# A change to a kernel

A Trainium2 kernel in raw Bass. Each change is traced through the code before it is run; then its result is given, and at the end why.

## The inputs

From the reference program:

~~~python
D_MODEL = 1024
BATCH = 1
SEQ = 512
DEPTH = 1
N_META = 16
BLOCK_Q = 128
EPS = 1e-6
NEG_INF = -1e30
SSM_WIDTH = D_MODEL // 2
SSM_GROUP = 16
SSM_GROUPS = SSM_WIDTH // SSM_GROUP
SSM_STATE = 64
DT_MIN = 1e-3
DT_MAX = 1e-1
ATT_HEADS = 4
QK_DIM = 64
V_DIM = 2 * QK_DIM
ATT_WIDTH = ATT_HEADS * V_DIM
QK_COLS = ATT_HEADS * 2 * QK_DIM
IN_COLS = SSM_WIDTH + 2 * QK_COLS + ATT_WIDTH + 2 * D_MODEL
SPLITS = (SSM_WIDTH,
          SSM_WIDTH + QK_COLS,
          SSM_WIDTH + 2 * QK_COLS,
          SSM_WIDTH + 2 * QK_COLS + ATT_WIDTH,
          SSM_WIDTH + 2 * QK_COLS + ATT_WIDTH + D_MODEL)
D_FF = ((8 * D_MODEL // 3 + 127) // 128) * 128
CONV_W = 3
DEPTH_2 = 2
CHUNK = 64
D_MIX = D_MODEL
GROUP_W = D_MIX // 4
NORM_EPS = 1e-6
MASK_VALUE = -1e30
GATE_FLOOR = 1e-20
A_KERNEL = 31
B_HEADS = 4
B_DK = GROUP_W // B_HEADS
B_DV = GROUP_W // B_HEADS
C_HEADS = 4
C_HEADDIM = GROUP_W // C_HEADS
C_GROUPS = 2
C_STATE = 128
C_CONV = 4
D_HEADS = 4
D_Q_RANK = 256
def setup_inputs(seed=0):
    out = dict(first_inputs(seed))
    for name, value in second_inputs(seed + 1).items():
        if name != "x":
            out[name + "_2"] = value
    return out
def setup_inputs(seed=0):
    import zlib
    import numpy as np
    out = dict(_drawn_inputs(seed))
    spreads = {}
    factors = {'ssm_a_re': 8.0,
     'ssm_a_im': 2.803,
     'ssm_log_dt': 2.808,
     'ssm_b_re': 3.942,
     'ssm_b_im': 3.935,
     'ssm_c_re': 3.981,
     'ssm_c_im': 3.941,
     'ssm_glu_b': 8.0,
     'q_norm_g': 4.218,
     'k_norm_g': 4.335,
     'subln_g': 3.981,
     'conv_b': 6.959,
     'post_norm_g_2': 3.042,
     'a_dw_b_2': 4.817,
     'a_ln_g_2': 8.0,
     'a_ln_b_2': 8.0,
     'a_pw_b_2': 5.95,
     'b_norm_g_2': 6.365,
     'c_norm_g_2': 3.848,
     'd_qa_g_2': 8.0,
     'd_kva_g_2': 8.0}
    for name, (base, spread) in spreads.items():
        noise = np.random.default_rng([zlib.crc32(name.encode()), seed]).standard_normal(out[name].shape)
        drawn = base * np.exp(spread * noise) if base else spread * noise
        out[name] = jnp.asarray(drawn.astype(out[name].dtype))
    for name, factor in factors.items():
        out[name] = (out[name] * factor).astype(out[name].dtype)
    return out
~~~

## The kernel

This version passes the check below. Parts that the changes do not touch are left out, as marked.

~~~python
from contextlib import ExitStack
import numpy as np
import concourse.bass as bass
from concourse import mybir
F32 = mybir.dt.float32
I32 = mybir.dt.int32
ACT = mybir.ActivationFunctionType
ALU = mybir.AluOpType
AX = mybir.AxisListType
P = 128
D = 1024
KD = D // P
NMETA = 16
SEQ = 512
T = SEQ + NMETA
H = T // 2
WSLOTS = 4
# ... lines 18 to 20 left out
NPROJ = 28
HEADS = 4
LAM_INIT = 0.8 - 0.6
TILES = [(0, NMETA)] + [(NMETA + P * i, P) for i in range(4)]
LAG = 16
NBLK = SEQ // LAG
# ... lines 27 to 35 left out
CONSTS = [("ident", P), ("ones", P), ("pair64", P), ("mult", 28), ("rot", P), ("dist", T), ("mlamask", SEQ), ("causal", P),
          ("blk8", 8), ("negslope", HEADS + 1), ("invf", 1), ("sgn", 1), ("sel4", 4 * P), ("keep", SEQ)]
def columns(table):
    at, out = 0, {}
# ... lines 40 to 45 left out
CC, NCC = columns(CONSTS)
PHASE1 = ["u0", "u1", "u2", "u3", "q0", "q1", "nq0", "q2", "nq1", "q3", "nq2", "k0", "nq3", "tr0", "tr1", "tr2", "tr3",
# ... lines 48 to 56 left out
class Tally:
    def __init__(self, who, eng, sems):
        self.who, self.eng, self.sems, self.base = who, eng, sems, {}
    def __call__(self, name, add=1):
        self.base[name] = self.base.get(name, 0) + add
        return self.now(name)
    def now(self, name):
        return self.sems[name], self.base.get(name, 0)
def build(nc, a, out):
    with ExitStack() as ctx:
        def sb(name, shape, dt=F32):
            return ctx.enter_context(nc.sbuf_tensor(name, shape, dt))
        SEMS = {}
        def sem(name):
            SEMS[name] = ctx.enter_context(nc.semaphore(name))
            return SEMS[name]
        PS = [ctx.enter_context(nc.psum_tensor(f"PS{p}", [P, 2, 512], F32)) for p in range(4)]
        for p in range(4):
            sem(f"act_full{p}")
            sem(f"dve_full{p}")
            sem(f"free{p}")
        for k in range(KD):
            sem(f"x_in{k}")
# ... lines 80 to 86 stand in the diff
                     "mix_ready", "h_ready", "ffa", "ffc", "ffg", "x2_ready", "hid_done", "small_in", "lb_arg", "lb_th", "b_th",
                     "a_th", "b_kh", "b_m", "b_e", "b_t", "b_acc", "b_tok", "b_ve", "b_us", "b_s", "b_sq", "b_root", "a_ca", "a_xc",
                     "a_sq", "a_root", "a_x", "a_xt", "a_h", "gate_th", "qgz", "c_cx", "c_th", "c_x", "c_dtabs", "c_dtln", "c_dt",
                     "c_acb", "c_bt", "c_wd", "c_we", "c_wx", "c_d", "c_de", "c_cme", "c_hs", "c_sc", "c_yc", "c_sq", "c_root",
                     "d_sq", "d_root", "d_n", "d_qe", "d_trig_arg", "d_trig", "d_q", "d_v", "d_sc", "d_ex", "d_wt", "d_o", "y_ready",
                     "yo", "y_sq", "pos_in", "qst", "b_acc2"):
            sem(name)
        ring = sb("ring", [P, WSLOTS, 1024])
        X = sb("X", [P, KD, T])
        HN = sb("HN", [P, KD, T])
        R = sb("R", [P, T])
        PJ = sb("PJ", [P, NPROJ, T])
        V = sb("V", [P, 5, 512])
        par1 = sb("params1", [P, NV1])
        cst = sb("consts", [P, NCC])
        SC = sb("SC", [P, NSC])
        def c(name, lo=0, n=None, rows=P):
            s, e = CC[name]
            return cst[0:rows, s + lo:e if n is None else s + lo + n]
        def v1(name, k=0, n=1):
            return par1[:, V1[name][0] + k:V1[name][0] + k + n]
        at = [0]
# ... lines 109 to 129 left out
        POS = sb("POS", [P, SEQ], I32)
        COS = sb("COS", [P, SEQ])
        SIN = sb("SIN", [P, SEQ])
# ... lines 133 to 137 left out
        gate_room = PJ[:].rearrange("p a b -> p (a b)")[:, 12 * T:28 * T]
# ... lines 139 to 144 left out
        at[0] = 0
        QS = cut(T)
        KS = cut(T)
        SX = cut(3 * 2 * T, 3, 2, T)
        WC = cut(2 * T, 2, T)
        JK = cut(P)
        WT = cut(5 * P, 5, P)
# ... lines 152 to 158 left out
        at[0] = 0
        JK2 = cut(T)
        at[0] = 0
        TH = cut(4 * T, 4, T)
        at[0] = 0
# ... lines 164 to 168 left out
        hid = PJ[:].rearrange("p a b -> p (a b)")[:, 0:NFF * SEQ].rearrange("p (a b) -> p a b", a=NFF)
        PJ2 = PJ[:].rearrange("p a b -> p (a b)")[:, 0:NPROJ * SEQ].rearrange("p (a b) -> p a b", a=NPROJ)
        HNf = HN[:].rearrange("p a b -> p (a b)")
        XK = X[:, :, NMETA:T]
# ... lines 173 to 176 left out
        at[0] = 0
# ... lines 178 to 205 left out
        at[0] = 0
# ... lines 207 to 223 left out
        at[0] = 0
        at[0] = 6 * 512
# ... lines 226 to 241 left out
        def ps(p):
            return PS[p][:].rearrange("p a b -> p (a b)")
        def halves(p, rows=P):
            return PS[p][0:rows, :, 0:H]
        def two(ap):
            return ap.rearrange("p (a b) -> p a b", a=2)
        block = ctx.enter_context(nc.Block())
        @block.sync
        def _(sp):
            n = Tally("sp", sp, SEMS)
            head = 3 * P + 28
            sp.dma_start(cst[:, 0:head], a["cst"][:, 0:head]).then_inc(SEMS["ones_in"], 16)
            sp.dma_start(par1[:, :], a["par1"]).then_inc(SEMS["par_in"], 16)
# ... lines 255 to 257 left out
            def load(k):
                if k >= WSLOTS:
                    sp.wait_ge(*n(f"w_free{k % WSLOTS}"))
                sp.dma_start(ring[:, k % WSLOTS, :], w[k]).then_inc(SEMS[f"w_ready{k % WSLOTS}"], 16)
# ... lines 262 to 266 left out
            sp.dma_start(cst[:, head:], a["cst"][:, head:]).then_inc(SEMS["cst_in"], 16)
# ... lines 268 to 270 left out
            sp.wait_ge(SEMS["qk_n"], 1)
# ... lines 272 to 275 left out
            for t in range(KD):
                sp.wait_ge(SEMS["x2_ready"], LAYERS * KD + t + 1)
                sp.dma_start(out[t], XK[:, t, :]).then_inc(SEMS["out_done"], 16)
            sp.wait_ge(SEMS["out_done"], 16 * KD)
        @block.tensor
        def _(pe):
# ... lines 282 to 285 left out
            def put(p, counted=True):
                pe.wait_ge(*n.now(f"free{p}"))
                if counted:
                    n.base[f"free{p}"] = n.base.get(f"free{p}", 0) + 1
            def slot(k):
                pe.wait_ge(*n(f"w_ready{k}", 16))
            def freed(ins, k):
                ins.then_inc(SEMS[f"w_free{k}"], 1)
# ... lines 294 to 303 left out
            def chunk_in(b):
                s, value = n.now("hn_ready")
                pe.wait_ge(s, value - (KD - 1 - b))
            pe.wait_ge(SEMS["ones_in"], 16)
            norm_sum()
            def proj(k, p, first=False):
                slot(k % 4)
                put(p)
                for h in range(2):
                    for b in range(KD):
                        if first and h == 0:
                            chunk_in(b)
                        ins = mm(PS[p][:, h, 0:H], ring[:, k % 4, b * P:b * P + P], HN[:, b, h * H:h * H + H],
                                 start=(b == 0), stop=(b == KD - 1))
                        if h == 0 and b == 0:
                            freed(ins, (k - 1) % 4)
                ins.then_inc(SEMS[f"act_full{p}"], 1)
            def sumsq(name):
# ... lines 322 to 324 left out
                for h in range(2):
                    ins = mm(PS[p][:, h, 0:H], c("pair64"), R[:, h * H:h * H + H], start=True, stop=True)
                ins.then_inc(SEMS[f"act_full{p}"], 1)
            def cols132(p, i):
                return PS[p][:, i // 2, (i % 2) * NB4:(i % 2) * NB4 + NB4]
            def s5_out(a):
                p = BANK[f"y{a}"]
                pe.wait_ge(*n("s5_s"))
                put(p)
                for i in range(4):
                    k = 4 * i + a
                    mm(cols132(p, i), TOEP[:, k, :], SU[:, a, i, :], start=True, stop=False)
                    mm(cols132(p, i), S5C[:, 0, k, 32:160], SS[:, 0, i, 0:NB4], start=False, stop=False)
                    ins = mm(cols132(p, i), S5C[:, 1, k, 32:160], SS[:, 1, i, 0:NB4], start=False, stop=True)
                ins.then_inc(SEMS[f"act_full{p}"], 1)
            for j in range(4):
                proj(j, BANK[f"u{j}"], j == 0)
            proj(4, BANK["q0"])
            for j in (1, 2, 3):
                proj(4 + j, BANK[f"q{j}"])
                sumsq(f"nq{j - 1}")
            proj(8, BANK["k0"])
# ... lines 347 to 349 left out
            for g in range(4):
                p = BANK[f"tr{g}"]
                put(p)
                for x in range(8):
                    ins = nc.tensor.transpose(ps(p)[:, x * P:x * P + P], BB[:, g // 2, 8 * (g % 2) + x, :], c("ident"))
                ins.then_inc(SEMS[f"act_full{p}"], 1)
            proj(9, BANK["k1"])
# ... lines 357 to 359 left out
            for g in range(2):
# ... lines 361 to 367 left out
                ins.then_inc(SEMS[f"act_full{p}"], 1)
            pe.wait_ge(*n("s5_bt"))
            for a_ in range(4):
                for r in range(2):
# ... lines 372 to 375 left out
                    ins.then_inc(SEMS[f"act_full{p}"], 1)
            proj(10, BANK["k2"])
            sumsq("nk1")
            proj(11, BANK["k3"])
            sumsq("nk2")
            for p in range(3):
                put(p)
            for b in range(KD):
                if b % 2 == 0:
                    slot(b // 2)
                for t, (q0, rows) in enumerate(TILES):
                    ins = mm(PS[t // 2][0:rows, t % 2, :], HN[:, b, q0:q0 + rows],
                             ring[:, b // 2, (b % 2) * 512:(b % 2) * 512 + 512], start=(b == 0), stop=(b == KD - 1))
                    if b % 2 == 0 and t == 0:
                        freed(ins, (b // 2 - 1) % 4)
                    if b == KD - 1 and t in (1, 3, 4):
                        ins.then_inc(SEMS[f"act_full{t // 2}"], 1)
                if b == 0:
                    sumsq("nk3")
                if b == 1:
                    pe.wait_ge(*n("toep"))
                    s5_out(0)
# ... lines 398 to 417 stand in the diff
                pe.wait_ge(*n("w_comb"))
# ... lines 419 to 426 stand in the diff
                pe.wait_ge(*n("wt_ready"))
                put(1)
                for b in range(t + 1):
                    ins = mm(PS[1][0:rows, 0, 0:P], WT[:, b, 0:rows], V[:, b, bass.ds(h * P, P)],
                             start=(b == 0), stop=(b == t))
                ins.then_inc(SEMS["act_full1"], 1)
            n("wt_ready", 2)
            pe.wait_ge(SEMS["cst_in"], 16)
            pe.wait_ge(*n("qk_n"))
# ... lines 436 to 458 stand in the diff
                for t, (q0, rows) in enumerate(TILES):
                    ins = nc.tensor.transpose(ps(h)[:, t * P:t * P + rows], OR[0:rows, h * 5 + t, :], c("ident", 0, rows, rows))
                ins.then_inc(SEMS[f"act_full{h}"], 1)
            pe.wait_ge(*n("ys_gelu"))
            for m in range(4):
                if m % 2 == 0:
                    slot(m // 2)
                put(m, False)
                for h in range(2):
                    for b in range(4):
                        w0 = (m % 2) * 512 + b * P
                        ins = mm(PS[m][:, h, 0:H], ring[:, m // 2, w0:w0 + P], PJ[:, b, h * H:h * H + H],
                                 start=(b == 0), stop=(b == 3))
                        if m % 2 == 0 and h == 0 and b == 0:
                            freed(ins, (m // 2 - 1) % 4)
                ins.then_inc(SEMS[f"act_full{m}"], 1)
            pe.wait_ge(*n("ys_ready"))
            for i in range(2):
                for k in range(WSLOTS):
                    s = (2 + k) % 4
                    slot(s)
                    for x in range(2):
                        p = 2 * (k % 2) + x
                        put(p)
                        for h in range(2):
                            for b in range(4):
                                src = PJ[:, (8 + b) if x == 0 else (4 + b), h * H:h * H + H]
                                ins = mm(PS[p][:, h, 0:H], ring[:, s, (4 * x + b) * P:(4 * x + b) * P + P], src,
                                         start=(b == 0), stop=(b == 3))
                                if x == 0 and h == 0 and b == 0:
                                    freed(ins, (s - 1) % 4)
                        ins.then_inc(SEMS[f"dve_full{p}"], 1)
            pe.wait_ge(*n("mix_ready"))
            for i in range(2):
                for k in range(WSLOTS):
                    s = (2 + k) % 4
                    slot(s)
                    put(k)
                    for h in range(2):
                        for b in range(KD):
                            ins = mm(PS[k][:, h, 0:H], ring[:, s, b * P:b * P + P], PJ[:, 12 + b, h * H:h * H + H],
                                     start=(b == 0), stop=(b == KD - 1))
                            if h == 0 and b == 0:
                                freed(ins, (s - 1) % 4)
                    ins.then_inc(SEMS[f"dve_full{k}"], 1)
            norm_sum()
            for i in range(NFF // 2):
                for k in range(WSLOTS):
                    s = (2 + k) % 4
                    slot(s)
                    put(k)
                    for h in range(2 if k % 2 == 0 else 1):
                        for b in range(KD):
                            dst = PS[k][:, h, 0:257] if k % 2 == 0 else PS[k][:, 0, :]
                            src = HN[:, b, 14 + 257 * h:271 + 257 * h] if k % 2 == 0 else HN[:, b, NMETA:T]
                            if k == 0 and h == 0:
                                chunk_in(b)
                            ins = mm(dst, ring[:, s, b * P:b * P + P], src, start=(b == 0), stop=(b == KD - 1))
                            if h == 0 and b == 0:
                                freed(ins, (s - 1) % 4)
                    ins.then_inc(SEMS[f"act_full{k}" if k % 2 == 0 else f"dve_full{k}"], 1)
# ... lines 520 to 522 left out
            def down(s, k, start=False, stop=False):
                slot(s)
                for m in range(KD):
                    ins = mm(PS[m // 2][:, m % 2, :], ring[:, s, m * P:m * P + P], hid[:, k, :], start=start, stop=stop)
                    if m == 0:
                        freed(ins, (s - 1) % 4)
                    if stop and m % 2 == 1:
                        ins.then_inc(SEMS[f"dve_full{m // 2}"], 1)
# ... lines 531 to 537 left out
            for l in range(LAYERS):
                norm_sum(0, 1, 512)
                def project(k, p, first=False):
                    slot(k)
                    put(p)
                    for b in range(KD):
                        if first:
                            chunk_in(b)
                        ins = mm(PS[p][:, 0, :], ring[:, k, b * P:b * P + P], HN[:, b, 0:SEQ], start=(b == 0), stop=(b == KD - 1))
                        if b == 0:
                            freed(ins, (k - 1) % 4)
                    ins.then_inc(SEMS[f"act_full{p}"], 1)
                def gate(g, p):
                    project(g % WSLOTS, p)
# ... lines 552 to 556 left out
                for i in range(2):
                    for k in range(8):
# ... lines 559 to 565 left out
                        ins.then_inc(SEMS[f"dve_full{p}"], 1)
# ... lines 567 to 571 left out
                        ins = nc.tensor.transpose(ps(0)[:, o:o + P], KH[:, cc, t * P:t * P + P], c("ident"))
# ... lines 573 to 577 left out
                        ins = nc.tensor.transpose(ps(1)[:, o:o + P], PJ2[:, 4 + cc, t * P:t * P + P], c("ident"))
# ... lines 579 to 581 left out
                for t in range(4):
# ... lines 583 to 589 left out
                    ins.then_inc(SEMS[f"act_full{p}"], 1)
# ... lines 591 to 636 left out
                for h in range(HEADS):
# ... lines 638 to 645 left out
                    ins.then_inc(SEMS[f"act_full{p}"], 1)
                pe.wait_ge(*n("c_dt"))
                for g in range(2):
# ... lines 649 to 651 left out
                    ins.then_inc(SEMS[f"act_full{2 + g}"], 1)
# ... lines 653 to 663 left out
                        ins = nc.tensor.transpose(ps(1)[:, o:o + P], PJ2[:, 10 + cc, t * P:t * P + P], c("ident"))
# ... lines 665 to 669 left out
                        ins = nc.tensor.transpose(ps(0)[:, o:o + P], PJ2[:, 12 + cc, t * P:t * P + P], c("ident"))
# ... lines 671 to 676 left out
                ins.then_inc(SEMS["dve_full3"], 1)
# ... lines 678 to 691 left out
                ins.then_inc(SEMS["dve_full2"], 1)
# ... lines 693 to 709 left out
                def d_score(h, t):
                    p = 2 + t % 2
                    put(p)
                    mm(PS[p][:, 0, 0:t * P + P], QST[0:QKR, t * P:t * P + P], KF[0:QKR, h, 0:t * P + P],
                       start=True, stop=True).then_inc(SEMS[f"dve_full{p}"], 1)
# ... lines 715 to 718 left out
                        ins = nc.tensor.transpose(PS[0][:, t % 2, b * P:b * P + P], SD[:, t, b * P:b * P + P], c("ident"))
# ... lines 720 to 755 left out
                        ins = nc.tensor.transpose(PS[0][:, cc, t * P:t * P + P], OD[:, t, cc * P:cc * P + P], c("ident"))
                ins.then_inc(SEMS["dve_full0"], 1)
                pe.wait_ge(*n("y_ready"))
                for i in range(2):
                    for k in range(WSLOTS):
# ... lines 761 to 766 left out
                        ins.then_inc(SEMS[f"act_full{k}"], 1)
# ... lines 768 to 773 left out
        def _(act):
            n = Tally("act", act, SEMS)
            af = nc.scalar.activation
            def step(ins):
                ins.then_inc(SEMS["act_step"], 1)
                act.wait_ge(*n("act_step"))
            def mark(name):
                act.drain().then_inc(SEMS[name], 1)
            act.wait_ge(SEMS["eps_ready"], 1)
            def norm(src, ready, nb=2, width=H):
                for k in range(KD):
                    ready(k)
                    af(HN[:, k, 0:nb * width], src[:, k, :], ACT.Square).then_inc(SEMS["sq_ready"], 1)
                root(nb, width)
            def root(nb=2, width=H):
                act.wait_ge(*n("act_full0"))
                af(R[:, 0:nb * width].rearrange("p (a b) -> p a b", a=nb), PS[0][:, 0:nb, 0:width], ACT.Sqrt,
                   bias=epsc[:, 0:1], scale=1.0 / D).then_inc(SEMS["rms_root"], 1)
            act.wait_ge(SEMS["par_in"], 16)
            af(s5c[:, 0, :], par1[:, V1["ldt"][0]:V1["ldt"][1]], ACT.Exp).then_inc(SEMS["s5_dt"], 1)
# ... lines 794 to 799 left out
            step(act.drain())
            af(DK.rearrange("p a (i n) -> p a i n", i=4),
               MG[:, :, 4].rearrange("p (i a) -> p a i", a=4).unsqueeze(3).broadcast_to([P, 4, 4, NB4]),
               ACT.Copy).then_inc(SEMS["dk"], 1)
            def evac1(name, dst):
                p = BANK[name]
                act.wait_ge(*n(f"act_full{p}"))
                af(two(PJ[:, dst, :]), halves(p), ACT.Copy).then_inc(SEMS[f"free{p}"], 1)
            def square(dst):
                step(act.drain())
                af(R[:, :], PJ[:, dst, :], ACT.Square).then_inc(SEMS["qk_sq"], 1)
            def sqroot(name, j):
                p = BANK[name]
                act.wait_ge(*n(f"act_full{p}"))
                af(two(RT[:, j, :]), halves(p), ACT.Sqrt, bias=epsc[:, 0:1], scale=1.0 / 64).then_inc(SEMS[f"free{p}"], 1)
                mark("qk_root")
            def blocks4(a):
                for s_ in range(4):
                    af(SU[32 * s_:32 * s_ + 32, a, :, :], PJ[32 * a:32 * a + 32, 0:4, 3 - s_::4], ACT.Copy)
# ... lines 819 to 821 left out
            for r in range(2):
                ins = af(BB[:, r, :, 0:32], RAW[:, r, :, :], ACT.Copy)
# ... lines 824 to 826 left out
            step(act.drain())
            blocks4(0)
            blocks4(1)
            evac1("q0", 4)
# ... lines 831 to 837 left out
            evac1("k0", 8)
# ... lines 839 to 841 left out
            for g in range(4):
                p = BANK[f"tr{g}"]
                act.wait_ge(*n(f"act_full{p}"))
                af(SBT[:, g // 2, 8 * (g % 2):8 * (g % 2) + 8, :].rearrange("p k n -> p (k n)"), ps(p), ACT.Copy)\
                    .then_inc(SEMS[f"free{p}"], 1)
# ... lines 847 to 851 left out
            for g in range(2):
                p = BANK[f"km{g}"]
                act.wait_ge(*n(f"act_full{p}"))
                for s_ in range(4):
                    ins = af(TOEP[32 * s_:32 * s_ + 32, 8 * g:8 * g + 8, 96 - 32 * s_:P],
                             ps(p)[0:32, :].rearrange("p (k n) -> p k n", k=8)[:, :, 0:32 * s_ + 32], ACT.Copy)
                ins.then_inc(SEMS[f"free{p}"], 1)
            mark("toep_k")
            for a_ in range(4):
                for r in range(2):
                    p = BANK[f"x{a_}{'ri'[r]}"]
                    act.wait_ge(*n(f"act_full{p}"))
                    af(two(XS[:, a_, r, :]), halves(p), ACT.Copy).then_inc(SEMS[f"free{p}"], 1)
# ... lines 865 to 871 left out
            sqroot("nk3", 7)
            def s5_y(a):
                p = BANK[f"y{a}"]
                act.wait_ge(*n(f"act_full{p}"))
                act.sem_inc(SEMS["s5_s_free"], 1)
                for t in range(4):
                    ins = af(PJ[32 * a:32 * a + 32, 0:4, t::4].rearrange("p (i j) n -> p i j n", i=2),
                             PS[p][32 * t:32 * t + 32, :, 0:2 * NB4].rearrange("p i (j n) -> p i j n", j=2), ACT.Copy)
                ins.then_inc(SEMS[f"free{p}"], 1)
            s5_y(0)
            s5_y(1)
            act.wait_ge(*n("v_zero"))
            for t, (q0, rows) in enumerate(TILES):
                if t % 2 == 0:
                    act.wait_ge(*n(f"act_full{t // 2}"))
                ins = af(V[0:rows, t, :], PS[t // 2][0:rows, t % 2, :], ACT.Copy)
                if t in (1, 3, 4):
# ... lines 889 to 905 stand in the diff
                for j in range(2):
                    x = SX[0:rows, t % 3, j, 0:q0 + rows]
                    col = 2 * (t % 3) + j
                    af(x, x, ACT.Exp, bias=st[0:rows, MX + col:MX + col + 1], accum_out=st[0:rows, SM + col:SM + col + 1])
                mark("ex_ready")
            def turned(t):
# ... lines 912 to 919 stand in the diff
                rs = st[0:rows, RC5 + 2 * t:RC5 + 2 * t + 1]
                af(JK[0:rows, 0:P], PS[1][0:rows, 0, 0:P], ACT.Square, scale=rs, accum_out=st[0:rows, bass.ds(h * 5 + (OS + t), 1)])
# ... lines 922 to 951 stand in the diff
                af(PJ[:, h + 4, NMETA:T], ps(h)[:, P:P + SEQ], ACT.Copy, scale=lamc[:, 6:7]).then_inc(SEMS[f"free{h}"], 1)
            for m in range(4):
                act.wait_ge(*n(f"act_full{m}"))
                af(two(TH[:, m, :]), halves(m), ACT.Tanh, scale=0.5, bias=glub2[:, m:m + 1]).then_inc(SEMS["glu_th"], 1)
            for i in range(2):
                for k in range(WSLOTS):
                    act.wait_ge(*n("h_ready"))
                    af(HN[:, i * 4 + k, :], X[:, i * 4 + k, :], ACT.Square).then_inc(SEMS["sq_ready"], 1)
            root()
            for i in range(NFF // 2):
                for m in range(2):
                    act.wait_ge(*n(f"act_full{2 * m}"))
                    af(FA[:, :].rearrange("p (a b) -> p a b", a=2), PS[2 * m][:, :, 0:257], ACT.Copy).then_inc(SEMS["ffa"], 1)
                    act.wait_ge(*n("ffc"))
                    af(GL[:, :], CV[:, :], ACT.Gelu_apprx_tanh).then_inc(SEMS["ffg"], 1)
            act.wait_ge(*n("d_trig_arg"))
            af(COS[:, :], COS[:, :], ACT.Sin)
            af(SIN[:, :], SIN[:, :], ACT.Sin).then_inc(SEMS["d_trig"], 1)
            for l in range(LAYERS):
                norm(XK, lambda k: act.wait_ge(*n("x2_ready")), 1, 512)
                def evac(dst, p):
                    act.wait_ge(*n(f"act_full{p}"))
                    af(dst, PS[p][:, 0, :], ACT.Copy).then_inc(SEMS[f"free{p}"], 1)
# ... lines 975 to 977 left out
                step(act.drain())
                act.wait_ge(*n("lb_arg"))
                af(LB[:, 4:6], LB[:, 4:6], ACT.Tanh, scale=0.5).then_inc(SEMS["lb_th"], 1)
                af(PJ2[:, 0:2, :], PJ2[:, 0:2, :], ACT.Tanh, scale=0.5).then_inc(SEMS["b_th"], 1)
                for k in range(WSLOTS):
                    evac(PJ2[:, 8 + k, :], k)
                step(act.drain())
                af(PJ2[:, 8:10, :], PJ2[:, 8:10, :], ACT.Tanh, scale=0.5).then_inc(SEMS["a_th"], 1)
# ... lines 986 to 988 left out
                step(act.drain())
                act.wait_ge(*n("act_full0"))
                af(KHT.rearrange("p a b -> p (a b)"), ps(0), ACT.Copy).then_inc(SEMS["free0"], 1)
                act.wait_ge(*n("act_full1"))
                af(VT.rearrange("p a b -> p (a b)"), ps(1), ACT.Copy).then_inc(SEMS["free1"], 1)
# ... lines 994 to 996 left out
                for t in range(4):
                    p = 2 + t % 2
                    act.wait_ge(*n(f"act_full{p}"))
                    for cc in range(2):
                        us = (US0, US1)[cc].rearrange("p (v i) -> p i v", i=NBLK)
                        ins = af(us[:, 8 * t:8 * t + 8, :], PS[p][:, cc, :].rearrange("p (i v) -> p i v", i=8), ACT.Copy)
                    ins.then_inc(SEMS[f"free{p}"], 1)
# ... lines 1004 to 1009 left out
                af(RD[:, 0, :], PS[0][:, 0, :], ACT.Sqrt, bias=epsc[:, 0:1], scale=1.0 / 256)
                af(RD[:, 1, :], PS[0][:, 1, :], ACT.Sqrt, bias=epsc[:, 0:1], scale=1.0 / P).then_inc(SEMS["free0"], 1)
# ... lines 1012 to 1015 left out
                step(act.drain())
                act.wait_ge(*n("b_s"))
                af(FREE[0], PJ2[:, 22:26, :], ACT.Tanh, scale=0.5).then_inc(SEMS["gate_th"], 1)
# ... lines 1019 to 1021 left out
                af(RA, PS[1][:, 1, :], ACT.Sqrt, bias=epsc[:, 1:2], scale=1.0 / 256).then_inc(SEMS["a_root"], 1)
                act.wait_ge(*n("act_full2"))
                af(RB[:, :, :], PS[2][:, :, :], ACT.Sqrt, bias=epsc[:, 0:1], scale=1.0 / 64).then_inc(SEMS["b_root"], 1)
                act.wait_ge(*n("a_x"))
                af(SQA[:, :, :], CA[:, :, :], ACT.Tanh, scale=0.5).then_inc(SEMS["a_xt"], 1)
# ... lines 1027 to 1029 left out
                step(af(DD[0:4, 0, :], DD[0:4, 0, :], ACT.Exp, scale=-1.0))
# ... lines 1031 to 1035 left out
                af(KRR[rr, :], PS[0][rr, 0, :], ACT.Copy).then_inc(SEMS["free0"], 1)
                def query(h):
                    p = 2 + h % 2
                    act.wait_ge(*n(f"act_full{p}"))
                    af(QF[0:QKR, h, :], PS[p][0:QKR, 0, :], ACT.Copy, scale=QKR ** -0.5)
                    af(QR[rr, h, :], PS[p][rr, 1, :], ACT.Copy, scale=QKR ** -0.5).then_inc(SEMS[f"free{p}"], 1)
                query(0)
                query(1)
                step(act.drain())
# ... lines 1045 to 1048 left out
                af(PJ2[:, 10:16, :], CX[:, :, :], ACT.Tanh).then_inc(SEMS["c_th"], 1)
# ... lines 1050 to 1052 left out
                for g in range(2):
                    act.wait_ge(*n(f"act_full{2 + g}"))
                    af(EAB[:, 2 * g:2 * g + 2, :], PS[2 + g][:, :, :], ACT.Exp)
                    af(ACB[:, 2 * g:2 * g + 2, :], PS[2 + g][:, :, :], ACT.Copy).then_inc(SEMS[f"free{2 + g}"], 1)
                act.wait_ge(*n("act_full0"))
                af(COL.rearrange("p a b -> p (a b)"), ps(0)[:, 0:32], ACT.Copy).then_inc(SEMS["free0"], 1)
                mark("c_acb")
                act.wait_ge(*n("act_full0"))
                af(BT.rearrange("p a b -> p (a b)"), ps(0), ACT.Copy).then_inc(SEMS["free0"], 1)
                mark("c_bt")
                for g in range(2):
                    act.wait_ge(*n("act_full0"))
                    af(KF[0:64, 2 * g:2 * g + 2, :], PS[0][0:64, :, :], ACT.Copy).then_inc(SEMS["free0"], 1)
# ... lines 1066 to 1070 left out
                af(VD.rearrange("p a b -> p (a b)"), ps(1), ACT.Copy).then_inc(SEMS["free1"], 1)
                mark("d_v")
                def d_queries(h):
                    af(QST[0:QKR, :], QF[0:QKR, h, :], ACT.Copy).then_inc(SEMS["qst"], 1)
# ... lines 1075 to 1091 left out
                af(RC[:, :, :], PS[1][:, :, :], ACT.Sqrt, bias=epsc[:, 0:1], scale=1.0 / P).then_inc(SEMS["free1"], 1)
# ... lines 1093 to 1103 left out
                for i in range(2):
                    for k in range(WSLOTS):
                        act.wait_ge(*n(f"act_full{k}"))
                        af(PJ2[:, i * 4 + k, :], PS[k][:, 0, :], ACT.Square).then_inc(SEMS["y_sq"], 1)
                        af(HNY[:, i * 4 + k, :], PS[k][:, 0, :], ACT.Copy).then_inc(SEMS[f"free{k}"], 1)
                act.wait_ge(*n("act_full0"))
                af(R[:, 0:SEQ], PS[0][:, 0, :], ACT.Sqrt, bias=epsc[:, 0:1], scale=1.0 / D).then_inc(SEMS["rms_root"], 1)
        @block.gpsimd
        def _(pool):
            n = Tally("pool", pool, SEMS)
            tt = nc.gpsimd.tensor_tensor
            def step(ins):
                ins.then_inc(SEMS["pool_step"], 1)
                pool.wait_ge(*n("pool_step"))
# ... lines 1118 to 1126 left out
            for a_ in range(4):
# ... lines 1128 to 1137 left out
                if a_ == 1:
# ... lines 1139 to 1145 left out
                    nc.gpsimd.memset(V[:, 0, :], 0.0).then_inc(SEMS["v_zero"], 1)
            pool.wait_ge(SEMS["cst_in"], 16)
            for l in range(LAYERS):
                pool.wait_ge(*n("x2_ready", KD))
# ... lines 1150 to 1152 left out
                step(pool.drain())
# ... lines 1154 to 1199 left out
        def _(dve):
            n = Tally("dve", dve, SEMS)
            v = nc.vector
            tt, stt, ts = v.tensor_tensor, v.scalar_tensor_tensor, v.tensor_scalar
            def link(ins):
                ins.then_inc(SEMS["dve_step"], 1)
                dve.wait_ge(*n("dve_step"))
            def mark(name):
                dve.drain().then_inc(SEMS[name], 1)
            def post(name):
                dve.sem_inc(SEMS[name], 1)
            def join():
                link(dve.drain())
# ... lines 1213 to 1215 left out
            v.memset(junk[:, :], 0.0).then_inc(SEMS["eps_ready"], 1)
            for p in range(4):
                dve.sem_inc(SEMS[f"free{p}"], 1)
            def norm(x, gain, width, t0=0):
                dve.wait_ge(*n("rms_root"))
                link(v.reciprocal(R[:, 0:width], R[:, 0:width]))
                for k in range(KD):
                    stt(HN[:, k, 0:width], x[:, k, :], gain(k), R[:, 0:width], ALU.mult, ALU.mult).then_inc(SEMS["hn_ready"], 1)
            dve.wait_ge(SEMS["par_in"], 16)
# ... lines 1225 to 1234 left out
            dve.wait_ge(SEMS["ones_in"], 16)
            dve.wait_ge(SEMS["s5_dt"], 1)
# ... lines 1237 to 1266 left out
            for k in range(KD):
# ... lines 1268 to 1290 left out
            def pair(o0, o1, x0, x1, c0, c1, m, sign0, sign1):
                shape = [P, 16, m, 32]
                wide = lambda q: q.broadcast_to(shape)
# ... lines 1294 to 1301 left out
            raw = [RAW[:, x, :, :].unsqueeze(2) for x in range(4)]
            bb4, cc4 = (x.rearrange("p r k (s n) -> p r k s n", n=32) for x in (BB, S5C))
            pair(bb4[:, 0, :, 1:4], bb4[:, 1, :, 1:4], raw[0], raw[1], LR[:, :, 1:4].unsqueeze(3), LI[:, :, 1:4].unsqueeze(3), 3,
                 ALU.subtract, ALU.add)
            post("bb")
            pair(cc4[:, 0, :, 0:1], cc4[:, 1, :, 0:1], raw[2], raw[3], fr.unsqueeze(2).unsqueeze(3), nfi.unsqueeze(2).unsqueeze(3), 1,
                 ALU.add, ALU.subtract)
            link(ts(S5C[:, 1, :, 0:32], S5C[:, 1, :, 0:32], -1.0, None, ALU.mult))
            pair(cc4[:, 0, :, 1:5], cc4[:, 1, :, 1:5], cc4[:, 0, :, 0:1], cc4[:, 1, :, 0:1], LR[:, :, 1:5].unsqueeze(3),
                 LI[:, :, 1:5].unsqueeze(3), 4, ALU.add, ALU.subtract)
            post("cc")
            def qk_norm(j):
# ... lines 1314 to 1316 left out
                link(stt(PJ[:, 4 + j, :], PJ[:, 4 + j, :], gain, RT[:, j, :], ALU.mult, ALU.mult))
# ... lines 1318 to 1337 left out
                tt(s0, four(pr), four(t1), ALU.mult)
                tt(s1, four(pr), four(xr), ALU.mult)
                tt(t0, pi, xr, ALU.mult)
                link(tt(xi, pi, t1, ALU.mult))
                tt(s0, s0, four(t0), ALU.subtract)
                link(tt(s1, s1, four(xi), ALU.add))
                post("s5_s")
                post("s5_ph_free")
                qk_norm(4 + a_)
            post("qk_n")
            dve.wait_ge(*n("s5_s_free"))
            for x in (WC[:, :, 0:P], OR[:, 0::5, :], WT[:, 0, :], st):
                v.memset(x, 0.0)
            mark("s5_y")
            dve.wait_ge(*n("v_ready"))
            neglam = lamc[:, 4:5]
            dve.wait_ge(SEMS["cst_in"], 16)
# ... lines 1355 to 1365 stand in the diff
                                negate=True).then_inc(SEMS["sc_ready"], 1)
            def combine(t):
                q0, rows = TILES[t]
                keys = q0 + rows
                dve.wait_ge(*n("ex_ready"))
                o, rc_ = SM + 2 * (t % 3), RC5 + 2 * t
                link(v.reciprocal(st[0:rows, rc_:rc_ + 2], st[0:rows, o:o + 2]))
                link(stt(st[0:rows, RA5:RA5 + 1], st[0:rows, o:o + 1], neglam[0:rows], st[0:rows, rc_ + 1:rc_ + 2],
                         ALU.mult, ALU.mult))
                if t != 1:
                    dve.wait_ge(*n("wt_ready", 2 if t == 0 else 1))
                stt(WC[0:rows, t % 2, 0:keys], SX[0:rows, t % 3, 1, 0:keys], st[0:rows, RA5:RA5 + 1],
                    SX[0:rows, t % 3, 0, 0:keys], ALU.mult, ALU.add).then_inc(SEMS["w_comb"], 1)
                dve.wait_ge(*n("w_comb"))
            scores(0, 0)
            scores(0, 1)
            for h in range(HEADS):
# ... lines 1383 to 1396 left out
            tt(OR[:, :, :], OR[:, :, :], o.unsqueeze(2).broadcast_to([P, 5 * HEADS, P]), ALU.mult).then_inc(SEMS["o_norm"], 1)
            dve.wait_ge(*n("o_norm"))
            for m in range(4):
                dve.wait_ge(*n("glu_th"))
                ins = stt(PJ[:, 8 + m, :], TH[:, m, :], 1.0, PJ[:, m, :], ALU.add, ALU.mult)
            ins.then_inc(SEMS["ys_ready"], 1)
            for i in range(2):
                for k in range(WSLOTS):
                    p = 2 * (k % 2)
                    m = i * 4 + k
                    dve.wait_ge(*n(f"dve_full{p}"))
                    g = two(PJ[:, m + 12, :])
                    stt(g, g, 1.0, halves(p), ALU.add, ALU.mult).then_inc(SEMS[f"free{p}"], 1)
                    dve.wait_ge(*n(f"dve_full{p + 1}"))
                    stt(two(JK2[:, :]), two(PJ[:, m + 20, :]), 1.0, halves(p + 1), ALU.add, ALU.mult)\
                        .then_inc(SEMS[f"free{p + 1}"], 1)
                    join()
                    link(stt(PJ[:, m + 12, :], PJ[:, m + 12, :], 0.5, JK2[:, :], ALU.mult, ALU.add))
            post("mix_ready")
            for i in range(2):
                for k in range(WSLOTS):
                    dve.wait_ge(*n(f"dve_full{k}"))
                    if i == 0 and k == 0:
                        dve.wait_ge(SEMS["x_again"], 16 * KD)
                    x = two(X[:, i * 4 + k, :])
                    stt(x, halves(k), 0.5, x, ALU.mult, ALU.add).then_inc(SEMS[f"free{k}"], 1)
                    mark("h_ready")
            norm(X[:, :, :], lambda k: v1("g2", k), T)
            for i in range(NFF // 2):
                for m in range(2):
                    def col(name):
                        return par1[:, bass.ds(i * 2 + (m + V1[name][0]), 1)]
                    dve.wait_ge(*n("ffa"))
                    link(ts(CV[:, :], FA[:, 2:514], col("cw2"), col("cb"), ALU.mult, ALU.add))
                    link(stt(CV[:, :], FA[:, 1:513], col("cw1"), CV[:, :], ALU.mult, ALU.add))
                    stt(CV[:, :], FA[:, 0:512], col("cw0"), CV[:, :], ALU.mult, ALU.add).then_inc(SEMS["ffc"], 1)
                    mark(f"free{2 * m}")
                    dve.wait_ge(*n("ffg"))
                    dve.wait_ge(*n(f"dve_full{2 * m + 1}"))
                    tt(hid[:, i * 2 + m, :], GL[:, :], PS[2 * m + 1][:, 0, :], ALU.mult).then_inc(SEMS[f"free{2 * m + 1}"], 1)
# ... lines 1437 to 1443 left out
            for part in PI2:
                link(stt(ANG, KT, -part, ANG, ALU.mult, ALU.add))
# ... lines 1446 to 1453 left out
            for p in range(4):
                dve.wait_ge(*n(f"dve_full{p}"))
# ... lines 1456 to 1458 left out
            for l in range(LAYERS):
                dve.wait_ge(*n("small_in", 16))
                norm(XK, lambda k: v2("pre", k), SEQ)
                link(dve.drain())
# ... lines 1463 to 1507 left out
                for i in range(2):
                    for k in range(8):
                        s0 = i * (-8) + (LAG - k)
                        dve.wait_ge(*n("b_e"))
                        tt(MB[:, 1 - k % 2, :, :], EE[:, :, :], KP[:, :, bass.ds(s0 - 1, SEQ)], ALU.mult).then_inc(SEMS["b_m"], 1)
# ... lines 1513 to 1519 left out
                        dve.wait_ge(*n(f"dve_full{2 + k % 2}"))
                        tt(TM[:, k % 2, :, :], PS[2 + k % 2][:, :, :], VP[:, :, bass.ds(s0, SEQ)], ALU.mult)\
                            .then_inc(SEMS[f"free{2 + k % 2}"], 1)
# ... lines 1523 to 1530 left out
                stt(CA[:, :, :], m0, -1.0 / 256, CA[:, :, :], ALU.mult, ALU.add).then_inc(SEMS["a_xc"], 1)
# ... lines 1532 to 1544 left out
                stt(CK, CK, v2("kvg"), RD[:, 1, :], ALU.mult, ALU.mult).then_inc(SEMS["d_n"], 1)
# ... lines 1546 to 1566 left out
                stt(CA[:, :, :], SQA[:, :, :], 1.0, CA[:, :, :], ALU.add, ALU.mult).then_inc(SEMS["a_h"], 1)
# ... lines 1568 to 1575 left out
                stt(DD[0:4, 0, :], U4, -1.0, U4, ALU.mult, ALU.max).then_inc(SEMS["c_dtabs"], 1)
# ... lines 1577 to 1587 left out
                v.tensor_tensor_scan(AC4[0:4, :], c("keep", 0, SEQ, 4), U4, 0.0, ALU.mult, ALU.add).then_inc(SEMS["c_dt"], 1)
                dve.wait_ge(*n("c_th"))
                stt(PJ2[:, 10:16, :], PJ2[:, 10:16, :], 1.0, CX[:, :, :], ALU.add, ALU.mult).then_inc(SEMS["c_x"], 1)
# ... lines 1591 to 1612 left out
                dve.wait_ge(*n("dve_full2"))
# ... lines 1614 to 1628 left out
                dve.wait_ge(*n("dve_full3"))
# ... lines 1630 to 1639 left out
                stt(YC[:, :, :], YC[:, :, :], 0.5, PJ2[:, 20:22, :], ALU.mult, ALU.mult).then_inc(SEMS["c_yc"], 1)
                def scores(t):
                    p = 2 + t % 2
                    w_ = t * P + P
                    dve.wait_ge(*n(f"dve_full{p}"))
# ... lines 1645 to 1676 left out
                for k in range(KD):
                    stt(PJ2[:, 8 + k, :], HNY[:, k, :], v2("post", k), R[:, 0:SEQ], ALU.mult, ALU.mult).then_inc(SEMS["yo"], 1)
# ... lines 1679 to 1685 left out
    at = 0
# ... lines 1687 to 1692 left out
def layout(x):
# ... lines 1694 to 1751 left out
    dist = r - (np.arange(T)[None] - (SEQ - P + NMETA))
# ... lines 1753 to 1800 left out
~~~

## The check

Each version is built for the chip and then run in the instruction-level simulator with its race detector on. The run must end, and the outputs must be finite and agree with the reference within bounds. A version can fail by a data race, a semaphore race, a deadlock, NaN or inf, wrong values, a read of memory that it has not written, or a refusal by the build. The simulator fills memory that was never written with NaN and refuses most reads of bytes that still belong to an earlier tile.

## Change 1, to the kernel above

~~~diff
--- before.py
+++ after.py
@@ -80,7 +80,7 @@
         for k in range(WSLOTS):
             sem(f"w_ready{k}")
             sem(f"w_free{k}")
-        for name in ("par_in", "cst_in", "ones_in", "eps_ready", "v_zero", "v_ready", "s5_dt", "ys_gelu", "out_done", "dve_step", "act_step",
+        for name in ("par_in", "cst_in", "g_full", "g_free0", "g_free1", "ones_in", "eps_ready", "v_zero", "v_ready", "s5_dt", "ys_gelu", "out_done", "dve_step", "act_step",
                      "pool_step", "sq_ready", "rms_root", "hn_ready", "s5_x", "s5_ph", "s5_ph_free", "s5_s", "s5_s_free", "s5_y",
                      "trig_arg", "trig", "s5_in", "bb_raw", "bb", "cc", "s5_bt", "dk", "toep_z", "toep_k", "toep", "x_again", "qk_sq",
                      "qk_root", "qk_n", "sc_ready", "ex_ready", "w_comb", "wt_ready", "o_root", "o_norm", "glu_th", "ys_ready",
@@ -398,20 +398,31 @@
                 if b == 5:
                     s5_out(1)
             s5_out(2)
-            for k in range(16):
-                proj(16 + k, k % 4)
-                if k == 3:
-                    s5_out(3)
+            proj(16, 0)
+            proj(17, 1)
+            s5_out(3)
+            def gate_half(k, h):
+                if h == 0:
+                    slot(k % 4)
+                pe.wait_ge(*n.now(f"g_free{h}"))
+                n(f"g_free{h}")
+                for b in range(KD):
+                    ins = mm(PS[h][:, 1, 0:H], ring[:, k % 4, b * P:b * P + P], HN[:, b, h * H:h * H + H],
+                             start=(b == 0), stop=(b == KD - 1))
+                    if h == 0 and b == 0:
+                        freed(ins, (k - 1) % 4)
+                ins.then_inc(SEMS["g_full"], 1)
             def score(t):
                 q0, rows = TILES[t]
                 keys = q0 + rows
+                q = [QS[64 * j:64 * j + 64, q0:q0 + rows] for j in range(2)]
+                kk = [KS[64 * j:64 * j + 64, :] for j in range(2)]
                 for j in range(2):
                     put(2 + j)
-                    q = QS[64 * j:64 * j + 64, q0:q0 + rows]
-                    kk = KS[64 * j:64 * j + 64, :]
-                    ins = mm(PS[2 + j][0:rows, 0, 0:min(keys, 512)], q, kk[:, 0:min(keys, 512)], start=True, stop=True)
-                    if keys > 512:
-                        ins = mm(PS[2 + j][0:rows, 1, 0:keys - 512], q, kk[:, 512:keys], start=True, stop=True)
+                    ins = mm(PS[2 + j][0:rows, 0, 0:min(keys, 512)], q[j], kk[j][:, 0:min(keys, 512)], start=True, stop=True)
+                    if keys > 512 and j == 0:
+                        for i in range(2):
+                            ins = mm(PS[2][0:rows, 1, 16 * i:16 * i + 16], q[i], kk[i][:, 512:keys], start=True, stop=True)
                     ins.then_inc(SEMS[f"dve_full{2 + j}"], 1)
             def turn(t):
                 q0, rows = TILES[t]
@@ -419,8 +430,8 @@
                 put(0, False)
                 for b in range(t + 1):
                     k0 = TILES[b][0]
-                    ins = nc.tensor.transpose(ps(0)[:, b * P:b * P + rows], WC[0:rows, t % 2, k0:k0 + P],
-                                              c("ident", 0, rows, rows))
+                    o = PS[0][:, 0, (b - 1) * P:(b - 1) * P + rows] if b else PS[3][:, 1, 0:rows]
+                    ins = nc.tensor.transpose(o, WC[0:rows, t % 2, k0:k0 + P], c("ident", 0, rows, rows))
                 ins.then_inc(SEMS["act_full0"], 1)
             def weigh(h, t):
                 q0, rows = TILES[t]
@@ -436,23 +447,38 @@
             pe.wait_ge(*n("qst"))
             score(0)
             score(1)
+            put(0, False)
+            put(1, False)
+            gate_half(2, 0)
+            gate_half(2, 1)
             for h in range(HEADS):
+                g = 3 + 3 * h
                 score(2)
+                gate_half(g, 0)
                 turn(0)
                 score(3)
+                gate_half(g, 1)
                 weigh(h, 0)
                 turn(1)
                 score(4)
+                gate_half(g + 1, 0)
                 weigh(h, 1)
                 turn(2)
+                gate_half(g + 1, 1)
                 weigh(h, 2)
                 turn(3)
+                gate_half(g + 2, 0)
                 pe.wait_ge(*n("qst"))
                 score(0)
                 weigh(h, 3)
                 turn(4)
+                gate_half(g + 2, 1)
                 score(1)
                 weigh(h, 4)
+            gate_half(15, 0)
+            gate_half(15, 1)
+            for h in range(2):
+                pe.wait_ge(*n.now(f"g_free{h}"))
             pe.wait_ge(*n("o_norm"))
             for h in range(HEADS):
                 put(h)
@@ -889,17 +915,20 @@
                     ins.then_inc(SEMS[f"free{t // 2}"], 1)
             mark("v_ready")
             s5_y(2)
-            for k in range(16):
-                act.wait_ge(*n(f"act_full{k % 4}"))
-                af(two(PJ[:, 12 + k, :]), halves(k % 4), ACT.Tanh, scale=0.5).then_inc(SEMS[f"free{k % 4}"], 1)
-                if k == 3:
-                    s5_y(3)
-            act.wait_ge(*n("s5_y"))
-            step(act.drain())
-            af(PJ[:, 0:4, :], PJ[:, 0:4, :], ACT.Gelu_apprx_tanh).then_inc(SEMS["ys_gelu"], 1)
+            for k in range(2):
+                act.wait_ge(*n(f"act_full{k}"))
+                af(two(PJ[:, 12 + k, :]), halves(k), ACT.Tanh, scale=0.5).then_inc(SEMS[f"free{k}"], 1)
             def queries(h):
                 af(QS[:, :], PJ[:, h + 4, :], ACT.Copy)
                 af(KS[:, :], PJ[:, h + 8, :], ACT.Copy).then_inc(SEMS["qst"], 1)
+            act.wait_ge(*n("qk_n"))
+            queries(0)
+            s5_y(3)
+            step(act.drain())
+            af(PJ[:, 0:4, :], PJ[:, 0:4, :], ACT.Gelu_apprx_tanh).then_inc(SEMS["ys_gelu"], 1)
+            def gate(k, h):
+                act.wait_ge(*n("g_full"))
+                af(PJ[:, 12 + k, h * H:h * H + H], PS[h][:, 1, 0:H], ACT.Tanh, scale=0.5).then_inc(SEMS[f"g_free{h}"], 1)
             def exps(t):
                 q0, rows = TILES[t]
                 act.wait_ge(*n("sc_ready"))
@@ -912,8 +941,8 @@
                 q0, rows = TILES[t]
                 act.wait_ge(*n("act_full0"))
                 if t:
-                    af(WT[:, 1:t + 1, 0:rows], ps(0)[:, P:(t + 1) * P].rearrange("p (a b) -> p a b", b=P)[:, :, 0:rows], ACT.Copy)
-                af(WT[0:NMETA, 0, 0:rows], ps(0)[0:NMETA, 0:rows], ACT.Copy).then_inc(SEMS["wt_ready"], 1)
+                    af(WT[:, 1:t + 1, 0:rows], PS[0][:, 0, 0:t * P].rearrange("p (a b) -> p a b", b=P)[:, :, 0:rows], ACT.Copy)
+                af(WT[0:NMETA, 0, 0:rows], PS[3][0:NMETA, 1, 0:rows], ACT.Copy).then_inc(SEMS["wt_ready"], 1)
             def weighed(h, t):
                 q0, rows = TILES[t]
                 act.wait_ge(*n("act_full1"))
@@ -922,30 +951,40 @@
                 af(OR[0:rows, h * 5 + t, :], PS[1][0:rows, 0, 0:P], ACT.Copy, scale=rs).then_inc(SEMS["free1"], 1)
             for _ in range(2):
                 act.sem_inc(SEMS["wt_ready"], 1)
-            act.wait_ge(*n("qk_n"))
-            queries(0)
+            act.wait_ge(*n("s5_y"))
             exps(0)
             exps(1)
+            gate(2, 0)
+            gate(2, 1)
             for h in range(HEADS):
+                g = 3 + 3 * h
                 exps(2)
+                gate(g, 0)
                 turned(0)
+                gate(g, 1)
                 weighed(h, 0)
                 exps(3)
                 turned(1)
+                gate(g + 1, 0)
                 weighed(h, 1)
                 exps(4)
                 queries(h + 1)
                 turned(2)
+                gate(g + 1, 1)
                 weighed(h, 2)
                 turned(3)
+                gate(g + 2, 0)
                 exps(0)
                 weighed(h, 3)
                 turned(4)
+                gate(g + 2, 1)
                 exps(1)
                 weighed(h, 4)
+            gate(15, 0)
             step(act.drain())
             af(st[:, OS:OS + 5 * HEADS], st[:, OS:OS + 5 * HEADS], ACT.Sqrt, bias=epsc[:, 0:1], scale=1.0 / P)\
                 .then_inc(SEMS["o_root"], 1)
+            gate(15, 1)
             for h in range(HEADS):
                 act.wait_ge(*n(f"act_full{h}"))
                 af(PJ[:, h + 4, 0:NMETA], ps(h)[:, 0:NMETA], ACT.Copy, scale=lamc[:, 6:7])
@@ -1355,11 +1394,16 @@
             def scores(h, t):
                 q0, rows = TILES[t]
                 keys = q0 + rows
+                slope = cst[0:rows, bass.ds(h + CC["negslope"][0], 1)]
+                main = min(keys, 512)
                 for j in range(2):
                     dve.wait_ge(*n(f"dve_full{2 + j}"))
-                    stt(SX[0:rows, t % 3, j, 0:keys], c("dist", SEQ - P + NMETA - q0, keys, rows),
-                        cst[0:rows, bass.ds(h + CC["negslope"][0], 1)], ps(2 + j)[0:rows, 0:keys],
-                        ALU.mult, ALU.add).then_inc(SEMS[f"free{2 + j}"], 1)
+                    if j == 0 and keys > 512:
+                        far = c("dist", SEQ - P + NMETA - q0 + 512, 16, rows).unsqueeze(1).broadcast_to([rows, 2, 16])
+                        stt(SX[0:rows, t % 3, :, 512:keys], far, slope,
+                            PS[2][0:rows, 1, 0:32].rearrange("p (j k) -> p j k", j=2), ALU.mult, ALU.add)
+                    stt(SX[0:rows, t % 3, j, 0:main], c("dist", SEQ - P + NMETA - q0, main, rows), slope,
+                        PS[2 + j][0:rows, 0, 0:main], ALU.mult, ALU.add).then_inc(SEMS[f"free{2 + j}"], 1)
                 join()
                 col = MX + 2 * (t % 3)
                 v.tensor_reduce(st[0:rows, col:col + 2], SX[0:rows, t % 3, :, 0:keys], AX.X, ALU.max,
~~~

### Trace

1. The hunks, in order.
 - Semaphores: `g_full`, `g_free0` and `g_free1` are added.
 - PE gates: `proj(16..31)` becomes `proj(16,0)`, `proj(17,1)`, `s5_out(3)`, then `gate_half(k,h)` into `PS[h][:,1,0:H]`.
 - PE `score`: the 16 far keys of both j go to `PS[2][:,1,0:32]`.
 - PE `turn`: b=0 goes to `PS[3][:,1]`, b≥1 to `PS[0][:,0]`.
 - PE head loop: gate halves are woven in, with waits on `g_free` at the end.
 - ACT: two whole gates, `queries(0)`, `s5_y(3)`, Gelu, then `gate(k,h)` between attention steps; `turned` reads the new banks; the `s5_y` wait moves to before `exps(0)`.
 - DVE `scores`: one extra `stt` for far keys; the main part is limited to 512.

2. Gate count. Before the heads k=2 runs. Head h runs g=3+3h to g+2: 3,4,5; 6,7,8; 9,10,11; 12,13,14. Last comes 15. That is 14 k values, 28 halves. ACT has gate(2,·), the same g, g+1, g+2, and 15. Order in one head on PE is g/0, g/1, g+1/0, g+1/1, g+2/0, g+2/1, and on ACT the same. `g_full` is raised 1..28 by PE alone, and the Trainium skill (TensorE) says matmuls start and complete in program order. The counts agree.

3. `g_free{h}`: `pe.wait_ge(*n.now(...))` then `n(...)`. The first wait is ≥0, the second (k=3) ≥1, the last (k=15) ≥13, and the closing wait ≥14. ACT raises each 14 times. No initial increment exists and none is needed. Half h is overwritten only after its tanh. Before k=2, `put(0, False)` and `put(1, False)` wait for earlier users of PS0 and PS1.

4. Ring slots. `gate_half(k,0)` takes `slot(k % 4)` and frees `(k - 1) % 4` on its first matmul. k=2 takes slot 2 and frees 1 (from proj 17); k=3 takes 3 and frees 2; k=15 takes 3 and frees 2. The later `m=0` stage takes slot 0 and frees 3. `(k-1,1)` always precedes `(k,0)` on PE. The sequence matches the old one. Could SP now stall on loads whose frees occur during attention, before it issues the constants PE awaits? The load ranges around the `cst_in` DMA are left out, so no cycle is shown.

5. PSUM banks. Gates use the second banks of PS0 and PS1. `turn` b=1..4 uses columns 0..511 of PS0's first bank, exactly one bank. `weigh` uses PS1's first. Main scores use PS2 and PS3 first, far scores PS2 second, turn b=0 PS3 second. The seven uses have separate banks, so ACT reading a gate and PE writing a turn do not collide.

6. Is `PS[3][:,1]` reused while ACT reads it? `free3` comes from DVE, and the `free3` that PE has waited for does not cover ACT's newest read of it. But `turn(1)` follows `weigh(h,0)`, which waits `wt_ready` from `turned(0)`; `turn(4)` follows `weigh(h,3)`; the next head's `turn(0)` follows `weigh(h,4)`. The final `put(3)` also follows it. `pe.wait_ge(*n("wt_ready"))` closes this. For t=0 only b=0 is written, and ACT reads only 16 rows of that bank.

7. Far scores. keys is 16, 144, 272, 400, 528, so only t=4 enters. PE writes columns 0..15 with i=0 and 16..31 with i=1. DVE reads `[rows,2,16]` with distance start 400-400+512=512, length 16, ending at 528=T. It writes SX columns 512..527 for both j. It runs after `dve_full2`, which is attached after both matmuls. `free2` rises on the main `stt` after it on the strict FIFO Vector queue; `join()` drains before the maximum. SX buffer 1 was last read by `combine(1)` in DVE order, after `ex_ready`. One PSUM tensor input is legal.

8. A sharper question: the two far matmuls contract partitions 0..63 and 64..127, thus different row tiles, into the same bank. The second's `start=True` clears bits but not data, so values survive that. The Trainium skill (PSUM) says different row tiles may not access one bank at once, and that software must order them; no wait stands between them. On silicon this is a real hazard. Each is a PE access in one queue with disjoint bytes, and whether the check's race detector models row-tile concurrency is not shown. This remains an open risk of a bank conflict.

9. Progress. PE in a head: score2, A0, turn0, score3, A1, weigh0, turn1, score4, B0, weigh1, turn2, B1, weigh2, turn3, C0, score0, weigh3, turn4, C1, score1, weigh4. ACT at A1 needs PE past score3, which needs DVE to finish scores(2); that depends on no later ACT step. ACT at B0 needs score4, thus DVE scores(3), which needs PE score3; exps(2) has already run. C0 stands before the `qst` wait on PE and before exps(0) on ACT. `gate(15,0)` needs nothing later. Part of the DVE loop is left out, but its known waits form no cycle.

10. Early `queries(0)`. ACT waits `qk_n`, posted by DVE after the fourth state step. That step needs `s5_s_free` only from s5_y(0..2); the fourth free is awaited after the post. So `s5_y(3)` behind `qk_n` makes no deadlock. The PJ inputs of the copy are normalized by then.

11. Do QS and KS overlay state that `s5_out(3)` still reads? They are the first 2T elements of the scratch. DVE waits for the last `s5_s_free` before clearing WC, OR and WT, which suggests the scratch is reused from the S5 stage. ACT now writes QS and KS with only proj 17 known complete on PE. The S5 cuts are left out, so an overlap is neither shown nor excluded.

12. The Gelu no longer waits `s5_y`. That mark follows DVE memsets of WC, OR, WT and st, none of which Gelu reads. PJ 0..3 are written by ACT's `s5_y`, and `step(act.drain())` orders them. The moved wait precedes `exps(0)`, `turned` and `weighed`, the first ACT users of the cleared buffers. HN stays live during attention; the old code already cleared WC, OR and WT while later gates read HN, which supports separate storage.

13. End: PE waits both `g_free` values before the whole-bank transposes into PS0 and PS1. PJ 12..27 are complete before `ys_ready` consumers, since ACT passes gate(15,1) before the TH writes. Counts, banks and order close. The riskiest printed access is the far pair of step 8: its data order to DVE closes with `dve_full2`, but its row-tile overlap does not. The scratch overlap of step 11 is the second risk. No certain failure follows, so the forecast leans to a pass, with a data race as the main alternative.

Verdict before the run: it passes the check (chance of passing: 68 in 100).

### Result

The version failed with a data race.

~~~text
PsumBankConflict: PSUM bank conflict (core 0): PE WRITE(PS2) and the earlier PE WRITE(PS2) both use PSUM bank 5, partitions 0-31, and nothing orders them: the earlier instruction is PE instruction #486 and engine PE is only synchronized with PE instructions through #473. PSUM collision: two Tensor Engine matmuls from different row tiles (stationary operands at SBUF partitions 0 and 64, tiling mode 64x128) write the same PSUM bank quadrant (partitions 0-127 and 0-127) without ordering. The PE array runs different row tiles of one tiling mode concurrently; on trn2 this is NRT error 1004 (PSUM_COLLISION) at 4 or more fp32 columns per matmul and silently wrong sums at 1-2 columns.
Prior Instruction I-1073 :  PE Matmult out=[dt.float32@PS2_set+512:[[1024, 128], [1, 16]]] in=[dt.float32@SC_set+1040:[[17400, 64], [1, 16]], dt.float32@SC_set+400:[[17400, 64], [1, 128]]] start_tensor_calc=True stop_tensor_calc=True tile_size=(64, 128) tile_position=(0, 0) 
Current Instruction I-1074 :  PE Matmult out=[dt.float32@PS2_set+528:[[1024, 128], [1, 16]]] in=[dt.float32@SC_set+1114640:[[17400, 64], [1, 16]], dt.float32@SC_set+1114000:[[17400, 64], [1, 128]]] start_tensor_calc=True stop_tensor_calc=True tile_size=(64, 128) tile_position=(64, 0)  update:S[dve_full2]++1
~~~

## Trying a fix

Step 8 names this fault: PE #486 (I-1073, SBUF partition 0) and I-1074 (partition 64) both write PS2's second bank unordered. Other banks are busy, so the repair must make PE wait for the first far matmul's completion before issuing the second.

~~~diff
--- before.py
+++ after.py
@@ -82,5 +82,5 @@
             sem(f"w_free{k}")
         for name in ("par_in", "cst_in", "g_full", "g_free0", "g_free1", "ones_in", "eps_ready", "v_zero", "v_ready", "s5_dt", "ys_gelu", "out_done", "dve_step", "act_step",
-                     "pool_step", "sq_ready", "rms_root", "hn_ready", "s5_x", "s5_ph", "s5_ph_free", "s5_s", "s5_s_free", "s5_y",
+                     "pool_step", "far_step", "sq_ready", "rms_root", "hn_ready", "s5_x", "s5_ph", "s5_ph_free", "s5_s", "s5_s_free", "s5_y",
                      "trig_arg", "trig", "s5_in", "bb_raw", "bb", "cc", "s5_bt", "dk", "toep_z", "toep_k", "toep", "x_again", "qk_sq",
                      "qk_root", "qk_n", "sc_ready", "ex_ready", "w_comb", "wt_ready", "o_root", "o_norm", "glu_th", "ys_ready",
@@ -424,4 +424,7 @@
                         for i in range(2):
                             ins = mm(PS[2][0:rows, 1, 16 * i:16 * i + 16], q[i], kk[i][:, 512:keys], start=True, stop=True)
+                            if i == 0:
+                                ins.then_inc(SEMS["far_step"], 1)
+                                pe.wait_ge(*n("far_step"))
                     ins.then_inc(SEMS[f"dve_full{2 + j}"], 1)
             def turn(t):
~~~

`far_step` rises on completion of the first far matmul and PE waits for that count, 1 to 4 over the heads, so the row tiles no longer overlap. The next head's first far matmul is ordered by `free2`. The wait depends only on an issued matmul, so it adds no deadlock. Remaining risks are one more semaphore and a later fault, such as the left-out scratch layout or bank reuse, that this report hid. Chance of passing: 82 in 100.

The patched version passed the check.

The passing run bears out the cause and the new wait: no further fault showed in the simulator, and the patched version was not run on a chip. The patch cures the fault and keeps the packed far bank. It gives up the overlap of the first far matmul with the second and with the main product of j=1, which writes another bank. Moving both the wait and the second far matmul behind that product would keep the latter overlap, with `dve_full2` still raised by the second far matmul; moving the wait alone would bring the fault back.

## Why change 1 failed

The deciding rule is in the Trainium skill's PSUM page: two TensorE writes from different row tiles of one tiling mode may not be in one bank × quadrant together, and software must order them. Disjoint columns and one queue do not help. Before the change, `PS[2 + j][0:rows, 1, ...]` gave each far product its own bank.

A chip would be harmed: each far matmul has 16 fp32 columns, and that page measured error 1004 at four or more. This kernel on a chip: not run.

The trace in hindsight. Step 8 found the exact pair and the absent wait, and called it a real hazard on silicon. It then weakened this with one queue and disjoint bytes, which the PSUM page it cited rules out as protection, and left open whether the checker models row tiles. Step 13 accordingly leaned to a pass, and its "Counts, banks and order close" was false for the far bank. The slices `QS[64 * j:64 * j + 64, ...]`, the shared `PS[2][0:rows, 1, ...]` and the missing wait sufficed to forecast the failure.

Step 5 also miscounts: two gate banks, the first banks of `turn` and `weigh`, two main-score banks, the far bank and `turn`'s b=0 bank make eight uses, not seven. It compared only different uses and never two writes within the far bank.

The scratch overlap suspected in step 11 rests on code that the repair leaves alone. The patched version met no such race in the simulator, which settles nothing about a chip.

To carry over. When matmul outputs are packed into one PSUM bank, compare the start partitions of their contracted operands: different row tiles of one tiling mode into the same bank and quadrant need a completion wait or an explicit drain between them, even from one queue and at disjoint columns.
